# A change to a kernel

A Trainium2 kernel in raw Bass. Each change is traced through the code before it is run; then its result is given, and at the end why.

## The inputs

From the reference program:

~~~python
D_MODEL = 2048
BATCH = 1
SEQ = 256
DEPTH = 1
HEAD_DIM = 64
N_MIX_HEADS = D_MODEL // HEAD_DIM
A_HEADS = 3 * N_MIX_HEADS // 8
B_GROUPS = N_MIX_HEADS // 4
C_HEADS = N_MIX_HEADS - A_HEADS - B_GROUPS
A_WIDTH = A_HEADS * HEAD_DIM
B_WIDTH = B_GROUPS * HEAD_DIM
C_WIDTH = C_HEADS * HEAD_DIM
D_MIX = A_WIDTH + B_WIDTH + C_WIDTH
DILATED_PATTERNS = ((128, 1), (512, 4), (2048, 16))
BLOCK = 128
REL_BUCKETS = 32
REL_MAX_DISTANCE = 2048
CHUNK = 128
W_LORA = 64
A_LORA = 64
G_LORA = 256
C_LORA = W_LORA + A_LORA + G_LORA
C_IN_COLS = 3 * C_WIDTH + C_LORA
RWKV_GN_EPS = 64e-5
MEM_TOKENS = 256
MEM_HEADS = 4
MEM_HEAD_DIM = 128
MEM_INNER = MEM_HEADS * MEM_HEAD_DIM
D_FF = 5632
CONV_WIDTH = 3
IN_COLS = 3 * A_WIDTH + 2 * B_WIDTH + C_IN_COLS
NORM_EPS = 1e-6
NEG_INF = -1e30
DEPTH_2 = 2
HEAD_DIM_2 = 128
WINDOW = 128
RMS_EPS = 1e-6
NEG_INF_2 = -1e30
SWA_HEADS = 8
SWA_KV_HEADS = 2
SWA_WIDTH = SWA_HEADS * HEAD_DIM_2
SWA_KV_WIDTH = SWA_KV_HEADS * HEAD_DIM_2
def setup_inputs(seed=0):
    out = dict(first_inputs(seed))
    for name, value in second_inputs(seed + 1).items():
        if name != "x":
            out[name + "_2"] = value
    return out
def setup_inputs(seed=0):
    import zlib
    import numpy as np
    out = dict(_drawn_inputs(seed))
    spreads = {}
    factors = {'rwkv_a0': 3.366,
     'rwkv_k_k': 8.0,
     'rwkv_ln_bias': 8.0,
     'ffn_conv_b': 7.701,
     'norm_g_2': 8.0,
     'swa_sink_2': 8.0,
     'mla_q_norm_2': 8.0,
     'mla_w_uq_2': 3.237,
     'mla_kv_norm_2': 8.0,
     'diff_lambda_2': 2.766,
     'diff_subln_2': 8.0,
     'final_norm_2': 2.865}
    for name, (base, spread) in spreads.items():
        noise = np.random.default_rng([zlib.crc32(name.encode()), seed]).standard_normal(out[name].shape)
        drawn = base * np.exp(spread * noise) if base else spread * noise
        out[name] = jnp.asarray(drawn.astype(out[name].dtype))
    for name, factor in factors.items():
        out[name] = (out[name] * factor).astype(out[name].dtype)
    return out
~~~

## The kernel

This version passes the check below. Parts that the changes do not touch are left out, as marked.

~~~python
from contextlib import ExitStack
import math
import numpy as np
import concourse.bass as bass
from concourse import mybir
F32 = mybir.dt.float32
F32R = mybir.dt.float32r
I32 = mybir.dt.int32
ALU = mybir.AluOpType
ACT = mybir.ActivationFunctionType
AX = mybir.AxisListType
P = 128
S = 256
TB = S // P
D = 2048
KB = D // P
HD = 64
A_H, B_G, C_H = 12, 8, 12
A_W, B_W, C_W = A_H * HD, B_G * HD, C_H * HD
# ... lines 20 to 38 left out
class Chain:
    def __init__(self, new, name):
        self.pe, self.act, self.dve, self.pool = (new(f"{name}_{e}") for e in ("pe", "act", "dve", "pool"))
        self.n = [0, 0, 0, 0]
class Steps:
    def __init__(self, chain, pe="", act="", dve="", pool=""):
        self.pe, self.act, self.dve, self.pool = chain.pe, chain.act, chain.dve, chain.pool
        self.pe0, self.act0, self.dve0, self.pool0 = chain.n
        self.value = {}
        for i, names in enumerate((pe, act, dve, pool)):
            for name in names.split():
                assert name not in self.value, name
                chain.n[i] += 1
                self.value[name] = chain.n[i]
        self.pe1, self.act1, self.dve1, self.pool1 = chain.n
    def __getitem__(self, name):
        return self.value[name]
class Stage:
    def __init__(self, count, name, src, groups, tok=None, ch=None, n_cols=512, units=4, kb=4,
                 wide=None):
        self.name, self.src, self.groups, self.tok, self.ch = name, src, groups, tok, ch
        self.n_cols, self.units, self.kb, self.n = n_cols, units, kb, kb * n_cols
        self.U, self.G = count["unit"], count["group"]
        count["unit"] += units * groups
        count["group"] += groups
        self.U1, self.G1 = count["unit"], count["group"]
        self.wide = wide
        self.left = None
        self.scalar_mid = self.vector_mid = self.scalar_end = self.vector_end = None
# ... lines 68 to 73 left out
def together(*parts):
    parts = list(parts)
    while parts:
        parts = [p for p in parts if next(p, "end") != "end"]
        yield
# ... lines 79 to 81 left out
def run(part):
    for _ in part:
        pass
# ... lines 85 to 98 left out
def hybrid_two_blocks(nc, I, out):
    with ExitStack() as ctx:
        def sb(name, shape, dt=F32):
            return ctx.enter_context(nc.sbuf_tensor(name, shape, dt))
        def new(name):
            return ctx.enter_context(nc.semaphore(name))
# ... lines 105 to 109 left out
        raw_flat = nc.alloc_sbuf_tensor_at("raw_flat", [P, 8192], F32, offset=base + 4 * 2 * KB * S)
# ... lines 111 to 114 left out
        ARENA = 22400
        arena = sb("arena", [P, ARENA])
# ... lines 117 to 124 left out
        PS = ctx.enter_context(nc.psum_tensor("PS", [P, 8, 512], F32))
# ... lines 126 to 133 left out
        def sp_(at, *dims):
            return view(spare, at, dims)
        def rw(at, *dims):
            return view(raw_flat, at, dims)
        def ar(at, *dims):
            return view(arena, at, dims)
        def sd(at, *dims):
            return view(side, at, dims)
        def par(name, k=0):
            return params[:, PARAM_AT[name] + k:PARAM_AT[name] + k + 1]
        def bcast(name, at, n):
            return bass.AP(I[name].tensor, at, [[0, P], [1, n]])
# ... lines 146 to 151 left out
        Z_QK, Z_V, Z_B, Z_C = 0, 3072, 4608, 6656
        CAT = 12032
# ... lines 154 to 161 left out
        cat = ar(CAT, TB, D)
# ... lines 163 to 165 left out
        zc = ar(Z_C, 21, S)
# ... lines 167 to 175 left out
        hi_made, lo_made, unit_used, act_evac, dve_evac, squared, gained = (
# ... lines 177 to 191 left out
        ST_MEM_K = Stage(count, "mem_k", w_cols(I["mem_wkv"][0], 0), 1, ch=(0, 512))
# ... lines 193 to 195 left out
        ST_CE = Stage(count, "c_end", w_cols(w_in, C0 + 256 + 2048, n_cols=384), 1, ch=(0, 384), n_cols=384,
                      wide=4)
# ... lines 198 to 200 left out
        ST_V0 = Stage(count, "v0", w_cols(w_in, 2 * A_W), 1, tok=(0, 512))
        ST_OUT = Stage(count, "w_out", w_cols(I["w_out"][0], 0), 4, tok=(0, 512))
# ... lines 203 to 218 left out
        class Group:
            def __init__(self, st, c, i=None):
                self.st, self.c, self.i = st, c, i
                self.parity = st.parity(c)
                if st.wide is not None:
                    self.bank = st.wide_bank(c)
                self.first = st.unit(c)
                self.g = self.plus(2, c)
            def plus(self, by, k):
                return k if self.i is None else self.i * by + k
            def unit(self, k):
                return self.plus(2 * self.st.units, self.first + k)
            def slot_filled(self, j):
                return self.plus(8 * self.st.units, 16 * ((self.first + j) // 4 + 1))
            def number(self, k):
# ... lines 234 to 242 stand in the diff
                dst, src = raw[:, slot, :st.n].rearrange("p (k n) -> p k n", k=st.kb), st.src(q.g, j)
                if isinstance(src, tuple):
                    half = st.n_cols // 2
                    sp.dma_start(dst[:, :, half:], src[1]).then_inc(right_landed[slot], 16)
                    dst, src = dst[:, :, :half], src[0]
                sp.dma_start(dst, src).then_inc(landed[slot], 16)
        def products_sync(sp, st):
            for g in range(st.groups):
                load_units(sp, Group(st, g))
        def split_hi(act, q, j):
            st, slot = q.st, (q.first + j) % 4
            if st is ST_UP:
                act.wait_ge(right_landed[slot], q.plus(32, 16 * (q.c + 1)))
            act.wait_ge(landed[slot], q.slot_filled(j))
            if q.first + j >= 2:
                act.wait_ge(unit_used, q.unit(j - 1))
            act.activation(w_hi[:, slot % 2, :st.n], raw[:, slot, :st.n], ACT.Copy).then_inc(hi_made, 1)
        def split_lo(dve, q, j):
            st, slot = q.st, (q.first + j) % 4
            dve.wait_ge(hi_made, q.unit(j + 1))
            dve.tensor_tensor(w_lo[:, slot % 2, :st.n], raw[:, slot, :st.n], w_hi[:, slot % 2, :st.n].bitcast(F32),
                              ALU.subtract).then_inc(lo_made, 1)
# ... lines 265 to 270 left out
        def group_scalar(act, q, before=None, made=0):
# ... lines 272 to 282 left out
        def group_vector(dve, q, before=None, made=0):
# ... lines 284 to 306 left out
        def products_scalar(act, st, before=None, made=0, more=False, opening=None):
            for g in range(st.groups):
                yield from opening if opening and g == 0 else group_scalar(act, Group(st, g), before, 0 if g else made)
                before = Group(st, g)
            if not more:
                last_scalar(act, before)
        def products_vector(dve, st, before=None, made=0, more=False, opening=None):
# ... lines 314 to 322 left out
        def multiply(pe, q, j):
            st, bank, slot = q.st, (2 * q.parity, 2 * q.parity + 1), (q.first + j) % 2
            if j == 0 and st.G + q.c >= 2:
                late = 0 if st.wide == 0 and q.c == 0 and q.i is None else -1
# ... lines 327 to 331 left out
            end = st.units * st.kb - 1
            last = None
            if st.tok:
                c0, n = st.tok
                at_once = bool(st.ch)
                for t in range(TB):
                    for k in range(st.kb):
                        kk = j * st.kb + k
                        o = PS[:, bank[1], t * n:(t + 1) * n] if at_once else PS[:, bank[t], :n]
                        hi, lo = st.left(kk) if st.left else (h_hi[:, kk, :], h_lo[:, kk, :])
# ... lines 342 to 366 left out
        def products_tensor(pe, st, opening=None):
            if opening:
                yield from opening
            for g in range(1 if opening else 0, st.groups):
                for j in range(st.units):
                    multiply(pe, Group(st, g), j)
                    yield
# ... lines 374 to 522 left out
        def turn_pair_tensor(pe, j, n, block, ready=None):
            if n >= 4:
                pe.wait_ge(j.dve, j[f"lo{2 * n - 7 if j.single else n - 4}"])
            for k in (2 * n, 2 * n + 1):
                if ready:
                    ready(pe, k)
            for k in (2 * n, 2 * n + 1):
                for t in range(TB):
                    at = ((k % 2) * 2 + t) * P
                    last = pe.transpose(PS[:, turn_bank(n), at:at + P], block(t, k), ident[:, :])
            last.then_inc(j.pe, 1)
        def turn_pair_scalar(act, j, n, gain=None):
            act.wait_ge(j.pe, j[f"t{n}"])
            if j.single:
                for k in (2 * n, 2 * n + 1):
                    act.activation(h_hi[:, k, :], PS[:, turn_bank(n), (k % 2) * S:(k % 2 + 1) * S], ACT.Copy,
                                   scale=gain(k)).then_inc(j.act, 1)
            else:
                act.activation(h_hi[:, 2 * n:2 * n + 2, :].rearrange("p k n -> p (k n)"), PS[:, turn_bank(n), :],
                               ACT.Copy).then_inc(j.act, 1)
        def turn_pair_vector(dve, j, n, gain=None):
            if j.single:
                dve.wait_ge(j.act, j[f"hi{2 * n + 1}"])
                for k in (2 * n, 2 * n + 1):
                    dve.scalar_tensor_tensor(
                        out=h_lo[:, k, :], in0=PS[:, turn_bank(n), (k % 2) * S:(k % 2 + 1) * S], scalar=gain(k),
                        in1=h_hi[:, k, :].bitcast(F32), op0=ALU.mult, op1=ALU.subtract).then_inc(j.dve, 1)
            else:
                dve.wait_ge(j.act, j[f"hi{n}"])
                dve.tensor_tensor(h_lo[:, 2 * n:2 * n + 2, :].rearrange("p k n -> p (k n)"), PS[:, turn_bank(n), :],
                                  h_hi[:, 2 * n:2 * n + 2, :].rearrange("p k n -> p (k n)").bitcast(F32),
                                  ALU.subtract).then_inc(j.dve, 1)
        def opening_tensor(pe, st, j, block, ready=None):
            for n in range(4):
                turn_pair_tensor(pe, j, n, block, ready)
            for u in range(4):
                pe.wait_ge(j.dve, j[f"lo{4 * u + 3 if j.single else 2 * u + 1}"])
                multiply(pe, Group(st, 0), u)
                yield
                if u < 2:
                    turn_pair_tensor(pe, j, 4 + 2 * u, block, ready)
                    turn_pair_tensor(pe, j, 5 + 2 * u, block, ready)
        def opening_scalar(act, st, j, gain=None, rows=iter(()), made=1):
            for n in range(4):
                turn_pair_scalar(act, j, n, gain)
            run(rows)
            if not made:
                split_hi(act, Group(st, 0), 0)
            yield
            for u in range(1, 4):
                split_hi(act, Group(st, 0), u)
                if u < 3:
                    turn_pair_scalar(act, j, 2 + 2 * u, gain)
                    turn_pair_scalar(act, j, 3 + 2 * u, gain)
                yield
        def opening_vector(dve, st, j, gain=None, rows=iter(()), made=1):
            for n in range(4):
                turn_pair_vector(dve, j, n, gain)
            run(rows)
            if not made:
                split_lo(dve, Group(st, 0), 0)
            yield
            for u in range(1, 4):
                split_lo(dve, Group(st, 0), u)
                if u < 3:
                    turn_pair_vector(dve, j, 2 + 2 * u, gain)
                    turn_pair_vector(dve, j, 3 + 2 * u, gain)
                yield
# ... lines 591 to 596 left out
        def blocks_of(rows):
            return lambda t, k: rows[:, t, k * P:(k + 1) * P]
# ... lines 599 to 615 left out
        def prepare_tensor(pe):
# ... lines 617 to 620 left out
            for n in range(CB // 2):
# ... lines 622 to 625 left out
                for k in range(2):
                    for t_ in range(TB):
                        at = (t_ * 2 + k) * P
# ... lines 629 to 667 left out
        sgu = Steps(Chain(new, "sgu"),
                    pe="w0 w1 mix0 mix1", act="w0c w1c gelu0 gelu1 sq nsq", pool="w0m w1m var nvar",
                    dve="mean0 mean1 mean c0 c1 sq1 varm n0 n1 add00 gate00 add01 gate01 add10 gate10 add11 gate11 nsq1 nms x0 x1")
# ... lines 671 to 729 left out
        def gating_vector(dve):
# ... lines 731 to 737 left out
                dve.tensor_reduce(st["mean"][:, t_:t_ + 1], z_b[:, t_, B_W:], AX.X, ALU.add).then_inc(sgu.dve, 1)
            dve.wait_ge(sgu.dve, sgu["mean1"])
            dve.tensor_scalar(st["mean"], st["mean"], 1.0 / B_W, None, ALU.mult).then_inc(sgu.dve, 1)
# ... lines 741 to 743 left out
                dve.tensor_scalar(z_b[:, t_, B_W:], z_b[:, t_, B_W:], st["mean"][:, t_:t_ + 1], None, ALU.subtract)\
# ... lines 745 to 751 left out
            dve.tensor_scalar(st["var"], st["ssq"], 1.0 / B_W, EPS, ALU.mult, ALU.add).then_inc(sgu.dve, 1)
# ... lines 753 to 756 left out
                dve.scalar_tensor_tensor(out=z_b[:, t_, B_W:], in0=z_b[:, t_, B_W:], scalar=st["var"][:, t_:t_ + 1],
                                         in1=ln_gain, op0=ALU.mult, op1=ALU.mult).then_inc(sgu.dve, 1)
            yield
            for n in range(2):
                yield
                dve.wait_ge(sgu.pe, sgu[f"mix{n}"])
                c0, wide = A_W + 4 * n * HD, 4 * HD
# ... lines 764 to 774 left out
            square_vector(dve, cat[:, 1, A_W:A_W + B_W], z_b[:, 1, 0:B_W], st["nssq"]).then_inc(sgu.dve, 1)
            dve.wait_ge(sgu.act, sgu["nsq"])
# ... lines 777 to 783 left out
        def gating_gpsimd(pool):
# ... lines 785 to 788 left out
                                   channel_multiplier=-1).then_inc(sgu.pool, 1)
            pool.wait_ge(sgu.dve, sgu["varm"])
# ... lines 791 to 805 stand in the diff
            return sp_(MASKS + P * l, P)
        def bc4(m):
            return m.unsqueeze(1).to_broadcast([P, 4, P])
        def lane_of(name, banks, mem, mats, rr, sa, s1, solve, le):
            at_, first = mem
            return dict(name=name, chain=Chain(new, name), banks=banks, mats=mats, kk=at_(first, S), a=at_(first + S, S),
                        bt=at_(first + 2 * S, S), R=rr[0](rr[1], 2, P), SA=sa[0](sa[1], 2, P), S1=s1[0](s1[1], P),
                        X=solve[0](solve[1], 4, P), XT=solve[0](solve[1] + 512, 4, P),
# ... lines 814 to 829 stand in the diff
            inside = b >= 3
            j = Steps(lane["chain"],
                      pe="low lora nsum nbc bonus0 bonus pair0 pair1 pair2 pair3 bt mt "
# ... lines 833 to 843 left out
        def own(bank, c=0):
# ... lines 845 to 852 left out
        def recur_tensor(pe, j):
            lane, A, B, r, k, u0, u1, bs = block_views(j)
            mats, X, XT, U, a, kk, bt = (lane[n] for n in ("mats", "X", "XT", "U", "a", "kk", "bt"))
            R, SA, S1 = lane["R"], lane["SA"], lane["S1"]
            zero = zeros[rk_lanes.index(lane)]
            psA = PS[:, A, :].rearrange("p (i t) -> p i t", i=4)
# ... lines 859 to 865 stand in the diff
                pe.wait_ge(sgu.act, sgu["nsq"])
                pe.wait_ge(sgu.dve, sgu["x1"])
# ... lines 868 to 876 stand in the diff
            pe.matmul(PS[:, B, 0:2], u0[:, 0:P], head_two, start=True, stop=True)
            pe.matmul(PS[:, B, 2:4], u0[:, P:2 * P], head_two, start=True, stop=True).then_inc(j.pe, 1)
# ... lines 879 to 882 left out
            pe.matmul(PS[:, B, P:2 * P], u1[:, P:2 * P], ident[:, :], start=True, stop=True).then_inc(j.pe, 1)
# ... lines 884 to 929 left out
            for c in range(2):
# ... lines 931 to 947 left out
                if c == 0:
                    pe.wait_ge(j.dve, j["sa0"])
                    pe.matmul(PS[:, B, 0:P], bt[:, 0:P], SA[:, 0, :], start=True, stop=False)
                    pe.matmul(PS[:, B, 0:P], bt[:, P:2 * P], vt[:, 0, bs], start=False, stop=True).then_inc(j.pe, 1)
                    yield
            pe.wait_ge(j.dve, j["sa1"])
            for i in range(4):
                c, o = i // 2, PS[:, B, i * P:(i + 1) * P]
                pe.matmul(o, mats[:, i, 1, :], SA[:, c, :], start=True, stop=False)
                last = pe.matmul(o, mats[:, i, 3, :], vt[:, c, bs], start=False, stop=c == 0)
                if c:
# ... lines 959 to 966 stand in the diff
            R, S1, plus, minus, end, norm = (lane[n] for n in ("R", "S1", "plus", "minus", "end", "norm"))
            psB = PS[:, B, :].rearrange("p (i t) -> p i t", i=4)
            act.wait_ge(j.pe, j["lora"])
            act.activation(E, PS[:, A, 0:S], ACT.Sigmoid, bias=par("w0", j.b)).then_inc(j.act, 1)
            act.activation(a, PS[:, B, S:2 * S], ACT.Sigmoid, bias=par("a0", j.b)).then_inc(j.act, 1)
# ... lines 972 to 982 left out
            act.activation(end, end, ACT.Exp).then_inc(j.act, 1)
# ... lines 984 to 999 left out
            act.activation(bt, PS[:, B, 0:2 * P], ACT.Copy).then_inc(j.act, 1)
# ... lines 1001 to 1007 left out
            for c in range(2):
                act.wait_ge(j.pe, j[f"s{c}r"])
                act.activation(two(R[:, c, :]), own(B), ACT.Copy, scale=-1.0).then_inc(j.act, 1)
                yield
                if c == 0:
                    act.wait_ge(j.pe, j["state"])
                    for h in range(2):
                        hs = slice(HD * h, HD * h + HD)
                        act.activation(S1[hs, hs], PS[hs, B, hs], ACT.Copy, scale=end[hs, :]).then_inc(j.act, 1)
                    yield
            act.wait_ge(j.pe, j["out"])
# ... lines 1019 to 1026 stand in the diff
            SA, plus, minus, end, norm = (lane[n] for n in ("SA", "plus", "minus", "end", "norm"))
            zero = zeros[rk_lanes.index(lane)]
            psA = PS[:, A, :].rearrange("p (i t) -> p i t", i=4)
            psB = PS[:, B, :].rearrange("p (i t) -> p i t", i=4)
            yield
            dve.wait_ge(j.act, j["sig_e"])
            for c in range(TB):
                cs = slice(c * P, (c + 1) * P)
                dve.tensor_tensor_scan(L[:, cs], all_ones, E[:, cs], 0.0, ALU.mult, ALU.add).then_inc(j.dve, 1)
# ... lines 1036 to 1044 left out
            dve.tensor_scalar(norm, PS[:, B, 0:2 * TB], 1e-24, None, ALU.max).then_inc(j.dve, 1)
# ... lines 1046 to 1060 left out
            dve.tensor_scalar(end, L[:, P - 1:P], -RATE, plus[:, 0:1], ALU.mult, ALU.add).then_inc(j.dve, 1)
            dve.wait_ge(j.dve, j["end0"])
            dve.tensor_tensor(end, end, minus[:, 1:2], ALU.add).then_inc(j.dve, 1)
            yield
            dve.wait_ge(j.act, j["f1"])
            dve.tensor_tensor(a, a, E, ALU.mult).then_inc(j.dve, 1)
            dve.tensor_tensor(k, k, E, ALU.mult).then_inc(j.dve, 1)
            dve.wait_ge(j.act, j["g1"])
            dve.tensor_tensor(r, r, u1, ALU.mult).then_inc(j.dve, 1)
            dve.wait_ge(j.act, j["hh"])
            dve.tensor_tensor(kk, kk, u0, ALU.mult).then_inc(j.dve, 1)
# ... lines 1072 to 1077 stand in the diff
                   .then_inc(j.dve, 1)
            yield
            dve.wait_ge(j.pe, j["mt"])
# ... lines 1081 to 1097 left out
            for c in range(2):
                dve.wait_ge(j.pe, j[f"s{c}m"])
                dve.tensor_copy(two(SA[:, c, :]), own(A)).then_inc(j.dve, 1)
                yield
# ... lines 1102 to 1109 stand in the diff
            yield
            pool.wait_ge(j.dve, j["nmax"])
            power_minus_half(pool, lane["norm"], 2 * TB).then_inc(j.pool, 1)
            yield
            for _ in range(5):
                yield
            for l in range(1, 7):
                yield
# ... lines 1118 to 1125 stand in the diff
            return c.rearrange("p (c h) -> p c h", c=TB).unsqueeze(3).to_broadcast([P, TB, 2, HD])
        def seg(c):
# ... lines 1128 to 1134 stand in the diff
            if j is not made:
# ... lines 1136 to 1142 stand in the diff
            yield
            yield
            yield
        def finish_scalar(act, j, made, sq):
            yt_b = yt[:, :, made.b * P:(made.b + 1) * P]
            yield
            act.wait_ge(j.dve, j["fcent"])
            act.activation(rows2(sq), yt_b, ACT.Square).then_inc(j.act, 1)
# ... lines 1151 to 1163 stand in the diff
            dve.tensor_scalar(mean, mean, 1.0 / HD, None, ALU.mult).then_inc(j.dve, 1)
            dve.wait_ge(j.dve, j["fmeans"])
            dve.tensor_tensor(y4, y4, over(mean), ALU.subtract).then_inc(j.dve, 1)
# ... lines 1167 to 1169 left out
            dve.tensor_reduce(seg(var), by_head(rows2(sq)), AX.X, ALU.add).then_inc(j.dve, 1)
            dve.wait_ge(j.dve, j["fvar"])
            dve.tensor_scalar(var, var, 1.0 / HD, GN_EPS, ALU.mult, ALU.add).then_inc(j.dve, 1)
            yield
            dve.wait_ge(j.pool, j["frstd"])
            dve.tensor_tensor(y4, y4, over(var), ALU.mult).then_inc(j.dve, 1)
# ... lines 1176 to 1188 stand in the diff
            v = vt[:, :, b * P:(b + 1) * P]
            pool.wait_ge(made.act, made["y1"])
            pool.wait_ge(made.dve, made["sa1"])
            if j is not made:
                pool.wait_ge(j.dve, j.dve0)
                pool.wait_ge(j.pe, j.pe0)
# ... lines 1195 to 1200 stand in the diff
            power_minus_half(pool, var, 2 * TB).then_inc(j.pool, 1)
            yield
            yield
        head_lanes = [dict(chain=Chain(new, f"da{i}"), bank=2 + i, s=m(at, 384), p=m(at + 384, 384), nm=col(2), den=col(2),
                           mean=col(2 * TB), var=col(2 * TB))
                      for i, (m, at) in enumerate(((sp_, 3328), (ar, 21248)))]
        DILATED = ((0, P), (P, S))
        side_jobs = []
        for n in range(A_H):
            j = Steps(head_lanes[n % 2]["chain"], pe="scores turned mixed", act="exp0 exp1 copied",
                      dve="max0 max1 neg recip put0 put1")
            j.kind, j.h, j.lane = "head", n, head_lanes[n % 2]
            side_jobs.append(j)
        a_norm = Steps(head_lanes[1]["chain"], act="sq", pool="rstd", dve="sq1 mean x0 x1")
        a_norm.kind, a_norm.lane, a_norm.ssq, a_norm.rstd = "norm", head_lanes[1], col(2), col(2)
# ... lines 1216 to 1218 left out
            j = Steps(lane["chain"], pe="fgate", act="fsq", dve=FIN_DVE, pool=FIN_POOL)
# ... lines 1220 to 1267 left out
        def dilated_vector(dve, j):
# ... lines 1269 to 1284 left out
            for t_ in range(TB):
                at = t_ * P + (h % 2) * HD
# ... lines 1287 to 1292 left out
        def attention_norm_scalar(act, j):
# ... lines 1294 to 1296 left out
            act.activation(attention_junk(0), cat[:, 0, 0:A_W], ACT.Square, accum_out=j.ssq[:, 0:1]).then_inc(j.act, 1)
            yield
        def attention_norm_vector(dve, j):
# ... lines 1300 to 1302 left out
            square_vector(dve, cat[:, 1, 0:A_W], attention_junk(1), j.ssq).then_inc(j.dve, 1)
            dve.wait_ge(j.act, j["sq"])
# ... lines 1305 to 1307 left out
            for t_ in range(TB):
                dve.tensor_scalar(cat[:, t_, 0:A_W], cat[:, t_, 0:A_W], j.rstd[:, t_:t_ + 1], None, ALU.mult)\
                   .then_inc(j.dve, 1)
            yield
        def attention_norm_gpsimd(pool, j):
# ... lines 1313 to 1318 stand in the diff
            elif j.kind == "norm":
                yield from attention_norm_tensor(pe, j)
            else:
                yield from finish_tensor(pe, j, j.made, j.lane["bank"])
# ... lines 1323 to 1364 left out
                    j = Steps(lane["chain"], pe=job["pe"], act=job["act"], dve=job["dve"])
# ... lines 1366 to 1685 left out
        for st in ST2:
# ... lines 1687 to 1806 left out
        def ranks_vector(dve, layer):
# ... lines 1808 to 1831 left out
            for t_ in range(TB):
                sin, cos = (trig[:, m, t_, :].unsqueeze(1).to_broadcast([P, 5, L2_HALF]) for m in (0, 1))
                yield
                x1, x2 = qr[:, t_, :, 0:L2_HALF], qr[:, t_, :, L2_HALF:]
# ... lines 1836 to 1862 left out
        def put_diff(dve, j, t_, ps, rden):
# ... lines 1864 to 1869 left out
            first = j.job["mate"]["steps"]
# ... lines 1871 to 1966 left out
                dve.tensor_copy(sd(MV + 512 * t_, 512), PS[:, j.lane["bank"], :]).then_inc(j.dve, 1)
# ... lines 1968 to 1993 left out
        t_out = turn_job()
# ... lines 1995 to 2006 left out
        def mixer_gain(k):
            return par("attn_gain", k) if k < 6 else par("sgu_gain", k - 6) if k < 10 else 1.0
# ... lines 2009 to 2014 stand in the diff
        def mixer(e, recur, side):
            run(together(*[one_by_one([recur(e, rk_jobs[b]) for b in (i, i + 3)]) for i in range(3)],
# ... lines 2017 to 2019 left out
        def some(part, n):
            for _ in range(n):
                next(part)
        def gains_then(dve, opening):
            yield from opening
            dve.wait_ge(gains_in, 16)
# ... lines 2026 to 2036 left out
        block = ctx.enter_context(nc.Block())
        @block.tensor
        def _(pe):
# ... lines 2040 to 2054 left out
            weave(products_tensor(pe, ST_B1), fill)
            fill = together(fill, gating_tensor(pe))
            weave(products_tensor(pe, ST_QK), fill)
# ... lines 2058 to 2065 stand in the diff
            for n in range(2):
                turn_pair_tensor(pe, t_o, n, blocks_of(o_mem))
            pe.wait_ge(t_o.dve, t_o.end)
# ... lines 2069 to 2088 left out
        def _(act):
# ... lines 2090 to 2103 left out
            run(products_scalar(act, ST_MEM_K, more=True,
                                opening=opening_scalar(act, ST_MEM_K, t_mem, gain_of("g_src"), rows)))
            act.wait_ge(rel_out, 16)
            act.dma_start(hankel, bass.AP(I["scratch"].tensor, 0, [[1, P], [384, A_H], [1, S]])).then_inc(rel_back, 16)
# ... lines 2108 to 2118 left out
            act.dma_start(mix_w, I["sgu_w"][0].rearrange("g i j -> i g j")).then_inc(sgu_in, 16)
            act.dma_start(ar(SBIAS, B_G), I["sgu_b_t"]).then_inc(sgu_in, 16)
            act.dma_start(ln_gain, bcast("sgu_norm_gain", 0, B_W)).then_inc(sgu_in, 16)
            fill = prepare_scalar(act)
            weave(products_scalar(act, ST_B1, before=end_of(ST_VB), more=True), fill)
            fill = together(fill, gating_scalar(act))
            weave(products_scalar(act, ST_QK, before=end_of(ST_B1), more=True), fill)
# ... lines 2126 to 2132 stand in the diff
            some(rows, 4)
            run(products_scalar(act, ST_MEM_Q, opening=opening_scalar(act, ST_MEM_Q, t_memq, gain_of("g_mem"), rows)))
            on_all_lanes(act, lane_scalar, mem_lanes)
# ... lines 2136 to 2148 left out
            for layer in range(LAYERS):
# ... lines 2150 to 2163 left out
                opening = opening_scalar(act, st["q"], t_l[layer], gain_of(f"g_l{layer}"), rows)
# ... lines 2165 to 2193 left out
        def _(dve):
# ... lines 2195 to 2203 left out
            run(products_vector(dve, ST_MEM_K, more=True,
                                opening=opening_vector(dve, ST_MEM_K, t_mem, gain_of("g_src"), rows)))
# ... lines 2206 to 2219 left out
            weave(products_vector(dve, ST_V0, before=end_of(ST_QK)), fill)
            run(fill)
            dve.tensor_scalar(one_minus_ka, params[:, PARAM_AT["k_a"]:PARAM_AT["k_a"] + CB], -1.0, 1.0, ALU.mult,
# ... lines 2223 to 2229 stand in the diff
            dve.wait_ge(add_out.dve, add_out["x1"])
            rows = rows_vector(dve, n_memq, x, cat)
            some(rows, 4)
# ... lines 2233 to 2243 left out
            dve.wait_ge(add_mem.dve, add_mem["x1"])
# ... lines 2245 to 2253 left out
            for layer in range(LAYERS):
# ... lines 2255 to 2263 left out
                opening = opening_vector(dve, st["q"], t_l[layer], gain_of(f"g_l{layer}"), rows)
# ... lines 2265 to 2281 left out
                run(products_vector(dve, st["out"],
                                    opening=opening_vector(dve, st["out"], t_mixed[layer], rows=diff_rows(dve, layer))))
            dve.wait_ge(gained, 12 + 4 * LAYERS)
            dve.wait_ge(dve_evac, ST2[-1]["out"].G1)
            square_vector(dve, x[:, 1, :], cat[:, 1, :], final.ssq).then_inc(final.dve, 1)
# ... lines 2287 to 2295 left out
        def _(pool):
# ... lines 2297 to 2300 left out
            pool.wait_ge(unit_used, ST_V0.U1)
            pool.wait_ge(sgu.dve, sgu["x1"])
            for lane, zero in zip(rk_lanes, zeros):
# ... lines 2304 to 2309 stand in the diff
            rows_gpsimd(pool, n_ffn)
            add_gpsimd(pool, add_ffn)
            for layer in range(LAYERS):
# ... lines 2313 to 2323 left out
                pool.wait_ge(d.dve, d["mean"])
                power_minus_half(pool, L2[layer]["ssq"], TB * 4).then_inc(d.pool, 1)
            pool.wait_ge(final.dve, final["mean"])
            power_minus_half(pool, final.rstd, 2).then_inc(final.pool, 1)
        @block.sync
        def _(sp):
            sp.wait_ge(mem_in, 16)
            products_sync(sp, ST_MEM_K)
# ... lines 2332 to 2350 stand in the diff
            products_sync(sp, ST_MEM_O)
            up_sync(sp)
            sp.wait_ge(add_mem.dve, add_mem["x1"])
            sp.dma_start(gains, bcast("sandwich_gains", 5 * D, D)).then_inc(gains_in, 16)
# ... lines 2355 to 2359 left out
            sp.dma_start(final_gain, bcast("final_norm_2", 0, D)).then_inc(final_in, 16)
            sp.wait_ge(final.dve, final["out1"])
            sp.dma_start(out[0, P:2 * P, :], cat[:, 1, :]).then_inc(out_done, 16)
# ... lines 2363 to 2367 left out
def constants():
# ... lines 2369 to 2382 left out
    masks = np.zeros((P, 1282), np.float32)
# ... lines 2384 to 2421 left out
~~~

## The check

Each version is built for the chip and then run in the instruction-level simulator with its race detector on. The run must end, and the outputs must be finite and agree with the reference within bounds. A version can fail by a data race, a semaphore race, a deadlock, NaN or inf, wrong values, a read of memory that it has not written, or a refusal by the build. The simulator fills memory that was never written with NaN and refuses most reads of bytes that still belong to an earlier tile.

## Change 1, to the kernel above

~~~diff
--- before.py
+++ after.py
@@ -234,9 +234,9 @@
                 return self.plus(2, self.st.G + self.c + k)
         def end_of(st):
             return Group(st, st.groups - 1)
-        def load_units(sp, q):
+        def load_units(sp, q, first=0, end=None):
             st = q.st
-            for j in range(st.units):
+            for j in range(first, end or st.units):
                 slot = (q.first + j) % 4
                 if q.first + j >= 4:
                     sp.wait_ge(lo_made, q.unit(j - 3))
@@ -791,15 +791,15 @@
             power_minus_half(pool, sgu_stats["var"], 2).then_inc(sgu.pool, 1)
             pool.wait_ge(sgu.dve, sgu["nms"])
             power_minus_half(pool, sgu_stats["nrstd"], 2).then_inc(sgu.pool, 1)
-        LORA = 4608
+        LORA = 0
         MASKS, PAIR = 6144, 7426
-        GUP, YT, LE = 4608, 0, 3584
-        LNG, LNB = 6144, 6912
+        GUP, YT, LE = 4096, 6144, (5632, 7680)
+        LNG, LNB = 0, C_W
         gup = rw(GUP, 2, C_W)
         yt = rw(YT, TB, C_W)
         level0_t = sp_(MASKS + 7 * P, P)
-        head_two = sp_(MASKS + 9 * P, 2)
-        all_ones = sp_(MASKS + 9 * P + 2, P)
+        HEAD_TWO = LORA + C_W
+        head_two, all_ones = rw(HEAD_TWO, 2), rw(HEAD_TWO + 2, P)
         pair_mask = sp_(PAIR, 512).bitcast(I32)
         RATE = math.exp(-0.5)
         def level_mask(l):
@@ -814,16 +814,16 @@
                         U=solve[0](solve[1] + 1024, 4, P), L=le[0](le[1], S), E=le[0](le[1] + S, S),
                         plus=col(2), minus=col(2), end=col(1), norm=col(2 * TB), mean=col(2 * TB), var=col(2 * TB))
         rk_lanes = [lane_of("rk0", (4, 5), (sd, 2048), sd(0, 4, 4, P), (sd, 2816), (sd, 3072), (sd, 3328), (sd, 3456),
-                            (rw, LE)),
-                    lane_of("rk1", (6, 7), (sd, 7040), sd(4992, 4, 4, P), (rw, 3072), (rw, 3328), (sd, 7808), (rw, 1536),
-                            (rw, LE + 512)),
+                            (rw, LE[0])),
+                    lane_of("rk1", (6, 7), (sd, 7040), sd(4992, 4, 4, P), (rw, 3584), (rw, 3840), (sd, 7808), (rw, 2048),
+                            (rw, LE[1])),
                     lane_of("rk2", (0, 1), (sp_, 0), sp_(4096, 4, 4, P), (sp_, 768), (sp_, 1024), (ar, 5376), (sp_, 1280),
-                            (sp_, 2816))]
+                            (ar, 5504))]
         zeros = [Steps(lane["chain"], pool="state products") for lane in rk_lanes]
         one_minus_ka, bonus = col(CB), col(2 * C_H)
         bonus3 = bonus.rearrange("p (t h) -> p t h", t=TB)
         rk_start = Steps(Chain(new, "rk_start"), dve="ka")
-        FIN_DVE, FIN_POOL = "fmean fmeans fcent fvar fvars fscale fgain fbias fbonus fout", "fvb frstd"
+        FIN_DVE, FIN_POOL = "fmean fmeans fcent fvar fvars fscale fgain fbonus fout", "fvb fvbb frstd"
         rk_jobs = {}
         for b in range(CB):
             lane = rk_lanes[b % 3]
@@ -859,7 +859,7 @@
             psB = PS[:, B, :].rearrange("p (i t) -> p i t", i=4)
             if j.first:
                 pe.wait_ge(lora_in, 32)
-                pe.wait_ge(masks_in, 32)
+                pe.wait_ge(masks_in, 16)
                 pe.wait_ge(prep.act, prep["vt2"])
                 pe.wait_ge(act_evac, ST_V0.G1)
                 pe.wait_ge(dve_evac, ST_V0.G1)
@@ -868,9 +868,9 @@
             else:
                 pe.wait_ge(j.dve, j.dve0)
                 pe.wait_ge(j.act, j.act0)
-            pe.matmul(PS[:, A, 0:S], arena[0:HD, LORA + j.b * P:LORA + (j.b + 1) * P], zc[0:HD, 18, :], start=True,
+            pe.matmul(PS[:, A, 0:S], raw_flat[0:HD, LORA + j.b * P:LORA + (j.b + 1) * P], zc[0:HD, 18, :], start=True,
                       stop=True).then_inc(j.pe, 1)
-            pe.matmul(PS[:, B, S:2 * S], arena[HD:P, LORA + j.b * P:LORA + (j.b + 1) * P], zc[HD:P, 18, :], start=True,
+            pe.matmul(PS[:, B, S:2 * S], raw_flat[HD:P, LORA + j.b * P:LORA + (j.b + 1) * P], zc[HD:P, 18, :], start=True,
                       stop=True).then_inc(j.pe, 1)
             yield
             pe.wait_ge(j.act, j["sq"])
@@ -959,8 +959,6 @@
                     last = pe.matmul(o, r[:, P:2 * P], S1, start=False, stop=True)
             last.then_inc(j.pe, 1)
             yield
-            if j.inside:
-                yield from finish_tensor(pe, j, j, A)
         def recur_scalar(act, j):
             lane, A, B, r, k, u0, u1, bs = block_views(j)
             XT, a, kk, bt, L, E = (lane[n] for n in ("XT", "a", "kk", "bt", "L", "E"))
@@ -1019,8 +1017,6 @@
             for c in range(TB):
                 act.activation(two(yt[:, c, bs]), own(B, c), ACT.Copy).then_inc(j.act, 1)
             yield
-            if j.inside:
-                yield from finish_scalar(act, j, j, L)
         def recur_vector(dve, j):
             lane, A, B, r, k, u0, u1, bs = block_views(j)
             mats, X, XT, U, a, kk, L, E = (lane[n] for n in ("mats", "X", "XT", "U", "a", "kk", "L", "E"))
@@ -1072,6 +1068,7 @@
             yield
             if j.first:
                 dve.wait_ge(zero.pool, zero["products"])
+                dve.wait_ge(masks_in, 48)
             for i in range(4):
                 dve.wait_ge(j.pe, j[f"pair{i}"])
                 dve.copy_predicated(mats[:, i, :, :].rearrange("p m t -> p (m t)"), pair_mask, PS[:, (A, B)[i % 2], :])\
@@ -1102,8 +1099,6 @@
                 if c == 0:
                     yield
             yield
-            if j.inside:
-                yield from finish_vector(dve, j, j, A, lane["mean"], lane["var"], L, E)
         def recur_gpsimd(pool, j):
             lane = j.lane
             yield
@@ -1118,8 +1113,6 @@
                 yield
             for _ in range(4):
                 yield
-            if j.inside:
-                yield from finish_gpsimd(pool, j, j, lane["var"], lane["E"])
         def by_head(ap):
             return ap.rearrange("p c (h n) -> p c h n", h=2)
         def over(c):
@@ -1128,7 +1121,7 @@
             return c.rearrange("p (c h) -> p c h", c=TB)
         def rows2(m):
             return m.rearrange("p (c n) -> p c n", c=TB)
-        def finish_tensor(pe, j, made, bank):
+        def finish_tensor(pe, j, made, bank, at=0):
             bs = slice(made.b * P, (made.b + 1) * P)
             pe.wait_ge(g_up_in, 16)
             pe.wait_ge(made.act, made["y1"])
@@ -1136,7 +1129,7 @@
                 pe.wait_ge(j.dve, j.dve0)
             for c in range(TB):
                 for k_ in range(2):
-                    last = pe.matmul(PS[:, bank, c * P:(c + 1) * P], zc[:, 19 + k_, c * P:(c + 1) * P], gup[:, k_, bs],
+                    last = pe.matmul(PS[:, bank, at + c * P:at + (c + 1) * P], zc[:, 19 + k_, c * P:(c + 1) * P], gup[:, k_, bs],
                                      start=k_ == 0, stop=k_ == 1)
             last.then_inc(j.pe, 1)
             yield
@@ -1151,13 +1144,13 @@
             yield
             yield
             yield
-        def finish_vector(dve, j, made, bank, mean, var, sq, vb_):
+        def finish_vector(dve, j, made, bank, mean, var, sq, vb_, at0=0, gates_made=None):
             b = made.b
             bs = slice(b * P, (b + 1) * P)
             yb, out_ = yt[:, :, bs], cat[:, :, A_W + B_W + b * P:A_W + B_W + (b + 1) * P]
             y4 = by_head(yb)
             def wide(at):
-                return rw(at + b * P, P).unsqueeze(1).to_broadcast([P, TB, P])
+                return ar(at + b * P, P).unsqueeze(1).to_broadcast([P, TB, P])
             dve.wait_ge(made.act, made["y1"])
             dve.tensor_reduce(seg(mean), y4, AX.X, ALU.add).then_inc(j.dve, 1)
             dve.wait_ge(j.dve, j["fmean"])
@@ -1176,13 +1169,14 @@
             dve.wait_ge(ln_in, 32)
             dve.wait_ge(j.dve, j["fscale"])
             dve.tensor_tensor(yb, yb, wide(LNG), ALU.mult).then_inc(j.dve, 1)
+            dve.wait_ge(j.pool, j["fvbb"])
             dve.wait_ge(j.dve, j["fgain"])
-            dve.tensor_tensor(yb, yb, wide(LNB), ALU.add).then_inc(j.dve, 1)
-            dve.wait_ge(j.dve, j["fbias"])
             dve.tensor_tensor(yb, yb, rows2(vb_), ALU.add).then_inc(j.dve, 1)
             dve.wait_ge(j.pe, j["fgate"])
+            if gates_made:
+                dve.wait_ge(gates_made.pe, gates_made["fgate"])
             dve.wait_ge(j.dve, j["fbonus"])
-            dve.tensor_tensor(out_, yb, PS[:, bank, 0:S].rearrange("p (c n) -> p c n", c=TB), ALU.mult).then_inc(j.dve, 1)
+            dve.tensor_tensor(out_, yb, PS[:, bank, at0:at0 + S].rearrange("p (c n) -> p c n", c=TB), ALU.mult).then_inc(j.dve, 1)
             yield
         def finish_gpsimd(pool, j, made, var, vb_):
             b = made.b
@@ -1195,6 +1189,10 @@
             pool.tensor_tensor(by_head(rows2(vb_)), by_head(v),
                                bonus3[:, :, 2 * b:2 * b + 2].unsqueeze(3).to_broadcast([P, TB, 2, HD]),
                                ALU.mult).then_inc(j.pool, 1)
+            pool.wait_ge(ln_in, 32)
+            pool.wait_ge(j.pool, j["fvb"])
+            pool.tensor_tensor(rows2(vb_), rows2(vb_), ar(LNB + b * P, P).unsqueeze(1).to_broadcast([P, TB, P]),
+                               ALU.add).then_inc(j.pool, 1)
             yield
             yield
             pool.wait_ge(j.dve, j["fvars"])
@@ -1313,6 +1311,23 @@
             pool.wait_ge(j.dve, j["mean"])
             power_minus_half(pool, j.rstd, 2).then_inc(j.pool, 1)
             yield
+        class Late:
+            def __init__(self, b, bank, at, work):
+                self.j, self.bank, self.at = rk_jobs[b], bank, at
+                self.sq, self.vb = ar(work, S), ar(work + S, S)
+        LATE = [Late(3, 2, 0, 4608), Late(4, 3, 0, 6016), Late(5, 2, S, 5504)]
+        def late_tensor(pe):
+            for lane in head_lanes:
+                pe.wait_ge(lane["chain"].dve, lane["chain"].n[2])
+            for e in LATE:
+                run(finish_tensor(pe, e.j, e.j, e.bank, e.at))
+        def late_scalar(act):
+            return [finish_scalar(act, e.j, e.j, e.sq) for e in LATE]
+        def late_vector(dve):
+            return [finish_vector(dve, e.j, e.j, e.bank, e.j.lane["mean"], e.j.lane["var"], e.sq, e.vb, e.at, LATE[-1].j)
+                    for e in LATE]
+        def late_gpsimd(pool):
+            run(together(*[finish_gpsimd(pool, e.j, e.j, e.j.lane["var"], e.vb) for e in LATE]))
         def side_tensor(pe, j):
             if j.kind == "head":
                 yield from dilated_tensor(pe, j)
@@ -2009,6 +2024,74 @@
         def mixer_made(e):
             for lane in rk_lanes + head_lanes:
                 e.wait_ge(lane["chain"].dve, lane["chain"].n[2])
+        def recurrence_made(e):
+            for late in LATE:
+                e.wait_ge(late.j.act, late.j["y1"])
+            for lane in head_lanes:
+                e.wait_ge(lane["chain"].dve, lane["chain"].n[2])
+        def out_opening_tensor(pe):
+            recurrence_made(pe)
+            block = blocks_of(cat)
+            for n in range(4):
+                turn_pair_tensor(pe, t_out, n, block)
+            late_tensor(pe)
+            for u in range(4):
+                pe.wait_ge(t_out.dve, t_out[f"lo{4 * u + 3}"])
+                multiply(pe, Group(ST_OUT, 0), u)
+                yield
+                if u == 1:
+                    mixer_made(pe)
+                if u < 2:
+                    for n in (4 + 2 * u, 5 + 2 * u):
+                        turn_pair_tensor(pe, t_out, n, block)
+        def out_opening_scalar(act):
+            ends = late_scalar(act)
+            for end in ends[:2]:
+                some(end, 2)
+            recurrence_made(act)
+            split_hi(act, Group(ST_OUT, 0), 0)
+            for n in range(2):
+                turn_pair_scalar(act, t_out, n, mixer_gain)
+            split_hi(act, Group(ST_OUT, 0), 1)
+            some(ends[2], 2)
+            for n in range(2, 4):
+                turn_pair_scalar(act, t_out, n, mixer_gain)
+            yield
+            for n in range(4, 6):
+                turn_pair_scalar(act, t_out, n, mixer_gain)
+            yield
+            split_hi(act, Group(ST_OUT, 0), 2)
+            for n in range(6, 8):
+                turn_pair_scalar(act, t_out, n, mixer_gain)
+            yield
+            split_hi(act, Group(ST_OUT, 0), 3)
+            yield
+        def out_opening_vector(dve):
+            ends = late_vector(dve)
+            for end in ends:
+                next(end)
+            for end in ends[:2]:
+                some(end, 2)
+            recurrence_made(dve)
+            split_lo(dve, Group(ST_OUT, 0), 0)
+            for n in range(2):
+                turn_pair_vector(dve, t_out, n, mixer_gain)
+            split_lo(dve, Group(ST_OUT, 0), 1)
+            for n in range(2, 4):
+                turn_pair_vector(dve, t_out, n, mixer_gain)
+            some(ends[2], 2)
+            for end in ends:
+                run(end)
+            yield
+            for n in range(4, 6):
+                turn_pair_vector(dve, t_out, n, mixer_gain)
+            yield
+            split_lo(dve, Group(ST_OUT, 0), 2)
+            for n in range(6, 8):
+                turn_pair_vector(dve, t_out, n, mixer_gain)
+            yield
+            split_lo(dve, Group(ST_OUT, 0), 3)
+            yield
         def lanes_made(e, made):
             for j in lanes_end(made):
                 e.wait_ge(j.dve, j.dve1)
@@ -2058,8 +2141,7 @@
             weave(products_tensor(pe, ST_V0), fill)
             run(fill)
             mixer(pe, recur_tensor, side_tensor)
-            mixer_made(pe)
-            run(products_tensor(pe, ST_OUT, opening_tensor(pe, ST_OUT, t_out, blocks_of(cat))))
+            run(products_tensor(pe, ST_OUT, out_opening_tensor(pe)))
             run(products_tensor(pe, ST_MEM_Q, opening_tensor(pe, ST_MEM_Q, t_memq, blocks_of(cat), rows_ready(n_memq))))
             on_all_lanes(pe, lane_tensor, mem_lanes)
             lanes_made(pe, mem_lanes)
@@ -2126,7 +2208,7 @@
             weave(products_scalar(act, ST_V0, before=end_of(ST_QK)), fill)
             run(fill)
             mixer(act, recur_scalar, side_scalar)
-            run(products_scalar(act, ST_OUT, opening=opening_scalar(act, ST_OUT, t_out, mixer_gain, made=0)))
+            run(products_scalar(act, ST_OUT, opening=out_opening_scalar(act)))
             split_hi(act, Group(ST_MEM_Q, 0), 0)
             act.wait_ge(add_out.dve, add_out["x0"])
             rows = rows_scalar(act, n_memq, x, cat)
@@ -2223,7 +2305,7 @@
                               ALU.add).then_inc(rk_start.dve, 1)
             mixer(dve, recur_vector, side_vector)
             run(products_vector(dve, ST_OUT,
-                                opening=gains_then(dve, opening_vector(dve, ST_OUT, t_out, mixer_gain, made=0))))
+                                opening=gains_then(dve, out_opening_vector(dve))))
             dve.wait_ge(squared, 4)
             dve.wait_ge(gained, 4)
             add_vector(dve, add_out, ssq4[0])
@@ -2304,6 +2386,7 @@
                 pool.memset(lane["S1"], 0.0).then_inc(zero.pool, 1)
                 pool.memset(lane["mats"], 0.0).then_inc(zero.pool, 1)
             mixer(pool, recur_gpsimd, side_gpsimd)
+            late_gpsimd(pool)
             add_gpsimd(pool, add_out)
             rows_gpsimd(pool, n_memq)
             add_gpsimd(pool, add_mem)
@@ -2332,19 +2415,30 @@
             sp.dma_start(x[:, :, :], I["x"][0].rearrange("(t p) d -> p t d", p=P)).then_inc(x_in, 16)
             for st in (ST_MEM_V, ST_BC, ST_C, ST_CE, ST_VB, ST_B1, ST_QK, ST_V0):
                 products_sync(sp, st)
+            sp.wait_ge(lo_made, ST_V0.U1 - 3)
+            sp.dma_start(raw_flat[0:HD, LORA:LORA + C_W], I["rwkv_w_up"][0]).then_inc(lora_in, 16)
+            sp.dma_start(raw_flat[HD:P, LORA:LORA + C_W], I["rwkv_a_up"][0]).then_inc(lora_in, 16)
+            sp.dma_start(rw(HEAD_TWO, 2 + P), I["masks"][:, 9 * P:]).then_inc(masks_in, 16)
             sp.wait_ge(unit_used, ST_V0.U1)
-            sp.dma_start(sp_(MASKS, 1282), I["masks"]).then_inc(masks_in, 16)
+            sp.dma_start(sp_(MASKS, 8 * P), I["masks"][:, 0:8 * P]).then_inc(masks_in, 16)
             sp.dma_start(pair_mask, I["pair_mask"]).then_inc(masks_in, 16)
-            sp.wait_ge(sgu.act, sgu["nsq"])
-            sp.wait_ge(sgu.dve, sgu["x1"])
-            sp.dma_start(arena[0:HD, LORA:LORA + C_W], I["rwkv_w_up"][0]).then_inc(lora_in, 16)
-            sp.dma_start(arena[HD:P, LORA:LORA + C_W], I["rwkv_a_up"][0]).then_inc(lora_in, 16)
             sp.dma_start(gup, I["rwkv_g_up"][0].rearrange("(k p) n -> p k n", p=P)).then_inc(g_up_in, 16)
-            sp.dma_start(rw(LNG, C_W), bcast("rwkv_ln_gain", 0, C_W)).then_inc(ln_in, 16)
-            sp.dma_start(rw(LNB, C_W), bcast("rwkv_ln_bias", 0, C_W)).then_inc(ln_in, 16)
+            for j in side_jobs[-2:]:
+                sp.wait_ge(j.pe, j["scores"])
+            sp.dma_start(ar(LNG, C_W), bcast("rwkv_ln_gain", 0, C_W)).then_inc(ln_in, 16)
+            sp.dma_start(ar(LNB, C_W), bcast("rwkv_ln_bias", 0, C_W)).then_inc(ln_in, 16)
+            sp.wait_ge(rk_jobs[5].pe, rk_jobs[5]["bonus"])
+            sp.wait_ge(rk_jobs[5].dve, rk_jobs[5]["l1"])
+            load_units(sp, Group(ST_OUT, 0), 0, 1)
+            sp.wait_ge(rk_jobs[4].pe, rk_jobs[4]["out"])
+            load_units(sp, Group(ST_OUT, 0), 1, 2)
+            sp.wait_ge(rk_jobs[5].pe, rk_jobs[5]["fgate"])
+            load_units(sp, Group(ST_OUT, 0), 2, 3)
             mixer_made(sp)
+            load_units(sp, Group(ST_OUT, 0), 3, 4)
             sp.dma_start(gains, bcast("sandwich_gains", D, D)).then_inc(gains_in, 16)
-            products_sync(sp, ST_OUT)
+            for g in range(1, ST_OUT.groups):
+                load_units(sp, Group(ST_OUT, g))
             products_sync(sp, ST_MEM_Q)
             sp.wait_ge(add_out.dve, add_out["x1"])
             sp.dma_start(gains, bcast("sandwich_gains", 3 * D, D)).then_inc(gains_in, 16)
~~~

### Trace

1. Hunks, in the diff's order.
- `load_units` gains `first`, `end`.
- `LORA`, `head_two`, `all_ones` move to raw slot 0. `GUP` is 4096, `YT` 6144, `LE` (5632, 7680). `LNG`/`LNB` move to arena 0 and 768.
- rk1 moves to raw 2048..4095; rk2's L/E go to arena 5504..6015. `FIN_DVE` loses `fbias`; `FIN_POOL` gains `fvbb`.
- PE's first wait on `masks_in` drops from 32 to 16; the LoRA matmuls read `raw_flat`.
- The `j.inside` finishes are removed. DVE gains `dve.wait_ge(masks_in, 48)`.
- `finish_*` get bank offsets, and the bias add moves to Pool.
- `Late` ends are added on banks 2, 2+S and 3, with new openings for `ST_OUT`.
- SP: three DMAs on `masks_in`, earlier LoRA loads, and `ST_OUT` group 0 loaded unit by unit.

2. Does the raw layout overlap? LORA 0..767, head_two 768..769, all_ones 770..897. rk1: X/XT/U 2048..3583, R 3584..3839, SA 3840..4095. gup 4096..5631, rk0 L/E 5632..6143, yt 6144..7679, rk1 L/E 7680..8191. The end is exactly 8192, with no overlap.

3. May SP overwrite slot 0 early? `sp.wait_ge(lo_made, ST_V0.U1 - 3)`: V0's four units are U1-4..U1-1, so this is the lo split of its first unit. `split_lo` waits `hi_made`, so both readers of slot 0 have finished. Slots 1 to 3 are first written by jobs that follow PE's waits on `act_evac`/`dve_evac` at `ST_V0.G1`, or by DMA after `unit_used >= ST_V0.U1`. Closed.

4. The count on `masks_in`. SP issues, in order:
`sp.dma_start(rw(HEAD_TWO, 2 + P), I["masks"][:, 9 * P:]).then_inc(masks_in, 16)`, then `sp.wait_ge(unit_used, ST_V0.U1)`, then the level masks `.then_inc(masks_in, 16)`, then `pair_mask` `.then_inc(masks_in, 16)`.
The total is 48, which DVE's wait meets only when all three have landed. PE waits for 16, meaning the first DMA.

5. Can 16 be reached without HEAD_TWO landed? SP's wait between the first and second DMA is on `unit_used`, which PE increments; it says nothing of the first DMA's completion. So all three can be in flight together. The Trainium skill, on DMA, states that completion is not FIFO per issuing engine, and that with two DMAs in flight on one semaphore a wait can pass before the first has fully landed, because the second's early engine increments fill the count. Example: HEAD_TWO has posted 12 of 16, the masks DMA posts 4 from its fast engines, and the value is 16. PE passes.

6. Is HEAD_TWO's landing proved some other way before its first read? PE also waits `lora_in` 32; those DMAs are issued before HEAD_TWO and prove nothing about it. The waits on `prep`, the evacuations and `sgu` are compute. PE then reads `head_two` in `pe.matmul(PS[:, B, 0:2], u0[:, 0:P], head_two, ...)`. DVE's scan reads `all_ones` after `sig_e`, which hangs on PE's `lora` and so on the same wait for 16. DVE's `masks_in, 48` comes later, before `copy_predicated`. Nothing printed orders these reads after the DMA. The wait can be met by different increments: a finding. The old code waited for the full 32.

7. Are the level masks safe? DVE waits 48 before pair_mask is read, and the printed users come after it. Block 8 of the masks (columns 1024..1151) is no longer loaded; whether a left-out line reads it cannot be seen.

8. Late work areas. Late 3: arena 4608..5119. Late 4: 6016..6527. Late 5: 5504..6015, rk2's own L/E. All lie in z_b (4608..6655); its gating is finished before PE's first job passes `sgu["x1"]`. S1 of rk2 is 5376..5503, disjoint. Pool waits `made.dve` `sa1` before writing vb over E. Closed by `pool.wait_ge(made.dve, made["sa1"])`.

9. LNG/LNB over arena 0..1535, the start of Z_QK. SP waits for `scores` of `side_jobs[-2:]`. If those are heads 10 and 11, the matmul readers have finished. The lines that append other side jobs, and `attention_junk`, are left out; this rests open, without a guess.

10. PSUM in the new opening. Banks 2 and 3 are reused after `late_tensor` waits for the head lanes' final DVE count. Late 3 and 5 share bank 2: PE writes columns 256..511 while DVE might read columns 0..255. Is that a collision? `dve.wait_ge(gates_made.pe, gates_made["fgate"])` makes every gate read follow the last late matmul. Closed. `ST_OUT`'s next group may use these banks, but PE runs `mixer_made` at u == 1, after all `fout`.

11. Deadlock in the opening. PE issues turns 0..3, then the late gates with no dependence on DVE's late part. ACT does `fsq` of 3 and 4, hi 0, turns 0 and 1, hi 1, then `fsq` of 5. DVE makes fcent for all three first. Pool interleaves the three ends and needs `fvars` of each in order. SP fills unit 0 after job 5's `bonus`/`l1`, unit 1 after rk4's `out`, unit 2 after `fgate`, unit 3 after `mixer_made`; no earlier step needs unit 3. PE's turns 6 and 7 follow `mixer_made`, which DVE reaches before its first yield. No cycle appears.

12. Slot reuse by those loads: unit 0 after the last readers of LORA/head_two/all_ones on in-order queues; unit 1 after rk1's last PE reads; unit 2 after the last gup read; unit 3 after yt's last read. Each has its wait.

13. Pool's `fvbb` reads what `fvb` wrote; `pool.wait_ge(j.pool, j["fvb"])` orders it. DVE waits `fvbb` before the add. Values are unchanged but for addition order.

14. Weighing. The one fault in printed lines is PE's `masks_in` wait for 16 on a semaphore that three unordered DMAs raise. It sits at the first recurrence job, ahead of the other new code. The forecast is that the race detector reports a semaphore race there; the doubt is that it may take one queue's DMAs as completing in order.

Verdict before the run: it fails with a semaphore race (chance of passing: 36 in 100).

### Result

The version failed with a semaphore race.

~~~text
SemaphoreRace: SP (I-16331) increments semaphore 128:masks_in from 16 to 32 and is not ordered after PE (I-2229)'s wait for it >= 16, which can be met by SP (I-16329) (incremented it to 16) and also by this update: on hardware the wait may pass after either.
~~~

## Trying a fix

Steps 4 to 6 found it: I-16329 is SP's HEAD_TWO load, I-16331 its level-mask load, and I-2229 PE's wait for 16 on `masks_in`. The repair can order the second increment after the first; an SP wait there keeps PE's early start.

~~~diff
--- before.py
+++ after.py
@@ -2421,4 +2421,5 @@
             sp.dma_start(rw(HEAD_TWO, 2 + P), I["masks"][:, 9 * P:]).then_inc(masks_in, 16)
             sp.wait_ge(unit_used, ST_V0.U1)
+            sp.wait_ge(masks_in, 16)
             sp.dma_start(sp_(MASKS, 8 * P), I["masks"][:, 0:8 * P]).then_inc(masks_in, 16)
             sp.dma_start(pair_mask, I["pair_mask"]).then_inc(masks_in, 16)
~~~

With SP waiting for 16, only HEAD_TWO can meet PE's wait, and both later increments follow the counted one. DVE's 48 still counts all three loads. HEAD_TWO needs nothing after SP's new wait, so no deadlock arises. The doubt lies in faults that the first race may hide: mask block 8, the side jobs' readers of arena 0 to 1535, and the slot reuse at the end of the mixer. Chance of passing: 77 in 100.

The patched version passed the check.

The run confirms that SP's wait for 16 removes the race, and no second fault shows in the simulator; the patched version was not run on a chip. The patch cures the fault and keeps PE's and DVE's counts. It gives up the overlap of the HEAD_TWO load with the level-mask load and SP's later loads. PE waiting for 48 would also serve, but PE would then wait for the level masks and `pair_mask` too.

## Why change 1 failed

For a wait for at least a count, an increment that the wait did not count is safe when it is ordered after the wait, or after the increments that the wait counted. The race message gives this rule's first half, and the Trainium skill's DMA page gives the reason on hardware. Before the change PE waited for 32, the full total of the two loads on `masks_in`, so no uncounted increment existed.

On a chip, PE could pass before `head_two` and `all_ones` have landed and read stale bytes, so harm is possible there; not run.

The trace in hindsight. The forecast of the trace was right. Steps 4 to 6 decided it and hold. Recounted: the raw layout in step 2 ends at 7680 + 512 = 8192; the late areas in step 8 lie inside 4608..6655. Step 9 and the block 8 remark in step 7 rested on left-out lines, and step 12 gave its slot readers without quoting waits. The patched version leaves those regions and waits unchanged and passes, so the doubts are settled for the simulator only. Step 14's doubt, that the detector might treat one queue's DMAs as ordered, is settled by the message: it does not here.

To carry over. When a change adds a DMA to a semaphore and lowers one wait to a partial count, check that each increment that the wait does not count is ordered after that wait or after the increments that it counts. A wait before the later DMA serves only if it proves one of the two; `sp.wait_ge(unit_used, ST_V0.U1)` proves neither here.
